# A change to a kernel

A Trainium2 kernel in raw Bass. Each change is traced through the code before it is run; then its result is given, and at the end why.

## The inputs

From the reference program:

~~~python
D_MODEL = 1024
BATCH = 1
SEQ = 1024
DEPTH = 1
RW_HEAD_DIM = 64
RW_WIDTH = D_MODEL // 2
RW_HEADS = RW_WIDTH // RW_HEAD_DIM
RW_DECAY_RANK = 64
RW_ICLR_RANK = 64
RW_GATE_RANK = 128
RW_GN_EPS = 64e-5
RET_QK_DIM = 64
RET_QK_WIDTH = D_MODEL // 2
RET_HEADS = RET_QK_WIDTH // RET_QK_DIM
RET_V_DIM = 2 * RET_QK_DIM
RET_V_WIDTH = RET_HEADS * RET_V_DIM
RET_CHUNK = 128
ROPE_BASE = 10000.0
RET_GN_EPS = 1e-5
D_FF = 2816
CONV_WIDTH = 3
RMS_EPS = 1e-6
RW_SIZES = (RW_WIDTH, RW_WIDTH, RW_WIDTH, RW_DECAY_RANK, RW_ICLR_RANK, RW_GATE_RANK)
RET_SIZES = (RET_QK_WIDTH, RET_QK_WIDTH, RET_V_WIDTH, RET_V_WIDTH)
RW_COLS = sum(RW_SIZES)
RET_COLS = sum(RET_SIZES)
IN_SIZES = (RW_COLS, RET_COLS, D_MODEL, D_MODEL)
IN_COLS = sum(IN_SIZES)
D_MIX = D_MODEL
D_POOL = D_MIX // 2
POOL_WINDOWS = (2, 4, 8, 16)
N_POOL_GROUPS = len(POOL_WINDOWS)
POOL_GROUP = D_POOL // N_POOL_GROUPS
HEAD_DIM = 64
D_ATTN = D_MIX - D_POOL
N_HEADS = D_ATTN // HEAD_DIM
N_KV_HEADS = 2
def setup_inputs(seed=0):
    out = dict(first_inputs(seed))
    for name, value in second_inputs(seed + 1).items():
        if name != "x":
            out[name + "_2"] = value
    return out
def setup_inputs(seed=0):
    import zlib
    import numpy as np
    out = dict(_drawn_inputs(seed))
    spreads = {}
    factors = {'rw_w2': 8.0, 'rw_lnx_b': 8.0, 'ffn_conv_b': 6.138, 'attn_sinks_2': 8.0}
    for name, (base, spread) in spreads.items():
        noise = np.random.default_rng([zlib.crc32(name.encode()), seed]).standard_normal(out[name].shape)
        drawn = base * np.exp(spread * noise) if base else spread * noise
        out[name] = jnp.asarray(drawn.astype(out[name].dtype))
    for name, factor in factors.items():
        out[name] = (out[name] * factor).astype(out[name].dtype)
    return out
~~~

## The kernel

This version passes the check below. Parts that the changes do not touch are left out, as marked.

~~~python
from contextlib import ExitStack
import numpy as np
import concourse.bass as bass
from concourse import mybir
F32 = mybir.dt.float32
F32R = mybir.dt.float32r
I32 = mybir.dt.int32
ALU = mybir.AluOpType
ACT = mybir.ActivationFunctionType
AX_X = mybir.AxisListType.X
P = 128
T = 1024
HALF = 512
D = 1024
KT = D // P
FF = 2816
FT = FF // P
# ... lines 18 to 21 left out
NB = T // P
# ... lines 23 to 29 left out
_n = 0
for _name, _w in (("g_mix_pre", 8), ("g_mix_post", 8), ("g_ffn_pre", 8), ("g_ffn_post", 8), ("g2_pre", 8),
                  ("g2_post", 8), ("mu_low", 2), ("rw", 40), ("conv", 176), ("pscale", 4), ("sinks", 8),
                  ("cdecay", 4), ("invf", 1), ("sgn", 1), ("counts", 60)):
# ... lines 34 to 40 stand in the diff
M_CENT_RET = NMAT
LATER = 10
B_LORA, T_LORA = 0, 0
B_RW, T_RW = 2, 2
RW_B, RW_T = 4 + LATER, 6 + LATER
# ... lines 46 to 59 stand in the diff
    rot_d = nc.dram_tensor("rotary_scratch", [P, 2, T], F32).ap()
    h_d = nc.dram_tensor("h_scratch", [P, KT, T], F32).ap()
    with ExitStack() as ctx:
# ... lines 63 to 71 left out
        whi = sb("whi", [P, 2, 1024], F32R)
        wlo = sb("wlo", [P, 2, 1024], F32R)
# ... lines 74 to 76 left out
        pp = sb("pp", [P, 15])
# ... lines 78 to 80 left out
        sm = sb("sm", [P, 24])
        x_at = base[0]
        xhi = sb("xhi", [P, KT, T], F32R)
        xlo = sb("xlo", [P, KT, T], F32R)
        arena = base[0]
        assert arena + 28 * 4096 <= nc.sbuf_usable_end, (arena + 28 * 4096, nc.sbuf_usable_end)
        def tiles(name, i, shape, dt=F32):
            return at(name, arena + 4096 * i, shape, dt)
        def m(i):
            return mat[:, i, :]
        def many(i, n):
            return m(i).unsqueeze(1).broadcast_to([P, n, P])
        def par_col(name, j=0):
            c = COLS[name] + j
            return prm[:, c:c + 1]
        psg = [ctx.enter_context(nc.psum_tensor(f"psg{b}", [P, T], F32)) for b in range(2)]
        psa = ctx.enter_context(nc.psum_tensor("psa", [P, 2, HALF], F32))
        psb = ctx.enter_context(nc.psum_tensor("psb", [P, 2, HALF], F32))
# ... lines 99 to 102 left out
        def sem(name):
            if name not in sems:
                sems[name] = ctx.enter_context(nc.semaphore(name))
            return sems[name]
        w_landed = [sem("w_landed0"), sem("w_landed1")]
        w_ready = sem("w_ready")
        w_used = sem("w_used")
        g_full = sem("g_full")
        g_free = [sem("g_free0"), sem("g_free1")]
# ... lines 112 to 153 left out
        RVT = tiles("RVT", 22, [P, 2, NB, P])
        RKT, RS = tiles("RKT", 24, [P, NB, P]), tiles("RS", 25, [P, NB, P])
        RP, RC = [tiles("RP0", 26, [P, NB, P]), spare("RP1", 6, [P, NB, P])], tiles("RC", 27, [P, P])
        rraw = [spare("rraw0", 0, [P, 2, T]), tiles("rraw1", 18, [P, 2, T])]
# ... lines 158 to 169 stand in the diff
        dy = at("dy", x_at, [P, KT, T])
        dh = at("dh", x_at + 32768, [P, KT, T])
        fhi, flo = tiles("fhi", 26, [P, 2, HALF], F32R), tiles("flo", 27, [P, 2, HALF], F32R)
        dsq = tiles("dsq", 24, [P, 2, HALF])
        dacc, drstd = tiles("dacc", 25, [P, T]), tiles("drstd", 26, [P, T])
        h2 = tiles("h2", 0, [P, KT, T])
        dsq8 = tiles("dsq8", 8, [P, KT, T])
# ... lines 177 to 195 left out
        def _(sp):
            def stream(first, end, shift):
                with sp.Fori(first // 2, end // 2) as i:
                    for u in range(2):
# ... lines 200 to 207 stand in the diff
            def split_block(i, u, width=D):
                pool.wait_ge(w_landed[u], 16 * i + 16)
                pool.wait_ge(w_used, 2 * i + u + 1)
                pool.sem_inc(go, 1)
                pool.tensor_copy(whi[:, u, 0:width], wraw[:, u, 0:width])
                pool.drain()
                pool.tensor_tensor(wlo[:, u, 0:width], wraw[:, u, 0:width], whi[:, u, 0:width].bitcast(F32),
                                   ALU.subtract).then_inc(w_ready, 1)
            def split_blocks(first, end, width=D):
                with pool.Fori(first // 2, end // 2) as i:
                    for u in range(2):
                        split_block(i, u, width)
            def add_squares(name, sq, acc):
                pool.wait_ge(sem(name + "_sq"), 2)
                pool.tensor_tensor(acc[:, :], sq[:, 0, :], sq[:, 1, :], ALU.add).then_inc(sem(name + "_added"), 2)
                for j in range(2, KT):
                    pool.drain()
                    pool.wait_ge(sem(name + "_sq"), j + 1)
                    pool.tensor_tensor(acc[:, :], acc[:, :], sq[:, j, :], ALU.add).then_inc(sem(name + "_added"), 1)
# ... lines 227 to 229 left out
            pool.sem_inc(sem("a_added"), 2)
            for j in range(KT // 2):
                pool.drain()
                pool.wait_ge(sem("a_sq"), j + 1)
                pool.tensor_tensor(pa_acc[:, :], pa_acc[:, :], pa_sq[:, j % 2, :], ALU.add
# ... lines 235 to 245 stand in the diff
                    pool.sem_inc(go, 1)
                    pool.tensor_tensor(wlo[:, u, :], wraw[:, u, :], whi[:, u, :].bitcast(F32),
                                       ALU.subtract).then_inc(w_ready, 1)
            for u in range(2):
                split_block(B_P2 // 2, u)
            add_squares("h2", dsq8, dacc)
            split_blocks(B_P2 + 2, NBLK)
            for j in BY_POOL:
                pool.wait_ge(sem("y_scaled"), j + 1)
                pool.tensor_tensor(y2[:, j, :], y2[:, j, :], h2[:, j, :], ALU.add).then_inc(sem("y_pool"), 1)
        @block.tensor
        def _(pe):
            pe.sem_inc(w_used, 1)
            def product(n, t, slot, b, use, rhs_hi, rhs_lo, kts=KT, col=0, first=True):
                pe.wait_ge(w_ready, n + 3)
                pe.wait_ge(g_free[b], use + 1)
                for half in range(2):
                    cols = slice(half * HALF, (half + 1) * HALF)
                    for k in range(kts):
                        w_cols = slice(col + k * P, col + (k + 1) * P)
                        mm = pe.matmul(psg[b][:, cols], whi[:, slot, w_cols], rhs_hi(k, cols),
                                       start=(k == 0), stop=False)
                        if first and half == 0 and k == 0:
                            mm.then_inc(w_used, 1)
                        pe.matmul(psg[b][:, cols], whi[:, slot, w_cols], rhs_lo(k, cols), start=False, stop=False)
                        mm = pe.matmul(psg[b][:, cols], wlo[:, slot, w_cols], rhs_hi(k, cols),
                                       start=False, stop=(k == kts - 1))
                mm.then_inc(g_full, 1)
            def x_h(k, cols):
                return xhi[:, k, cols]
            def x_l(k, cols):
# ... lines 277 to 282 left out
            def streamed(b0, t0, split, before, early=0, late=None):
                def feature(u, k, begins=False):
                    for half in range(2):
                        cols = slice(half * HALF, (half + 1) * HALF)
                        w_cols = slice(k * P, (k + 1) * P)
                        mm = pe.matmul(psg[u][:, cols], whi[:, u, w_cols], xhi[:, k, cols], start=(k == 0), stop=False)
                        if begins and half == 0:
                            mm.then_inc(w_used, 1)
                        pe.matmul(psg[u][:, cols], whi[:, u, w_cols], xlo[:, k, cols], start=False, stop=False)
                        mm = pe.matmul(psg[u][:, cols], wlo[:, u, w_cols], xhi[:, k, cols],
                                       start=False, stop=(k == KT - 1))
                    if k == KT - 1:
                        mm.then_inc(g_full, 1)
                def ready(u):
                    pe.wait_ge(w_ready, b0 + u + 3)
                    pe.wait_ge(g_free[u], t0 // 2 + 1)
                ready(0)
                for k in range(KT):
                    pe.wait_ge(split, before + k + 1)
                    feature(0, k, begins=(k == 0))
                    j = k - (KT - early)
                    if j >= 0:
                        if j == 0:
                            ready(1)
                        feature(1, j)
                if not early:
                    ready(1)
                for k in range(early, KT):
                    if late and k == KT - 2:
                        pe.wait_ge(sem(late[0] + "_added"), KT)
                        token_sums(late[1]).then_inc(sem("norm_tot"), 1)
                    feature(1, k, begins=(k == early))
                if late:
                    pe.wait_ge(sem("norm_exp"), NORM[late[0]] + 1)
                    spread(late[2]).then_inc(sem("norm_rep"), 1)
            def token_sums(src, head_cols=False):
                w_sum = m(M_BLK)[:, CH - 1:CH + 1] if head_cols else pp[:, 14:15]
                n = 2 if head_cols else 1
                for c in range(NB):
                    mm = pe.matmul(psa[:, 0, n * c:n * c + n], src[:, c * P:c * P + P], w_sum, start=True, stop=True)
                return mm
# ... lines 324 to 329 stand in the diff
                token_sums(acc).then_inc(sem("norm_tot"), 1)
                pe.wait_ge(sem("norm_exp"), NORM[name] + 1)
                spread(rstd).then_inc(sem("norm_rep"), 1)
            pe.wait_ge(consts_in, 16)
            norm_factor(pa_acc, pa_rstd, "a")
            streamed(B_LORA, T_LORA, sem("norm_split"), 0, early=4)
            with pe.Fori(0, PAIRS) as i:
                def later_products():
                    for f in range(LATER):
                        j = 6 + f
                        pe.wait_ge(w_ready, B_RW + RW_B * i + 4 + f + 3)
                        pe.wait_ge(g_free[j % 2], 8 * i + j // 2 + 2)
                        slot, ps = f % 2, psg[j % 2]
                        for half in range(2):
                            cols = slice(half * HALF, (half + 1) * HALF)
                            for k in range(KT):
                                w_cols = slice(k * P, (k + 1) * P)
# ... lines 347 to 505 left out
            def branch_products():
                for j in range(KT):
# ... lines 508 to 512 left out
                        pe.wait_ge(sem("op_split"), SPLIT_BEFORE["yrw"] + PAIRS)
                    for half in range(2):
                        cols = slice(half * HALF, (half + 1) * HALF)
                        for k in range(PAIRS):
                            w_cols = slice(k * P, (k + 1) * P)
# ... lines 518 to 609 left out
            def plain(b0, t0, pairs, first=0):
                with pe.Fori(first, pairs) as i:
                    for u in range(2):
# ... lines 613 to 623 stand in the diff
                pe.wait_ge(sem("f_split"), done + 1)
                for j in range(KT):
                    w_cols = slice(j * P, j * P + P)
                    if after_copy:
                        pe.wait_ge(sem("down_out"), j + 1)
                    mm = pe.matmul(banks[j], whi[:, u, w_cols], fhi[:, u, :], start=start, stop=False)
                    if j == 0:
                        mm.then_inc(w_used, 1)
# ... lines 632 to 634 left out
            pe.wait_ge(g_free[0], T_P2 // 2 + 1)
            pe.wait_ge(g_free[1], T_P2 // 2 + 1)
            for half in range(2):
                n0, k0 = B_DOWN + half * FT, half * FT
                down(n0, k0, 0, True, False, after_copy=(half == 1))
                down(n0 + 1, k0 + 1, 1, False, False)
                with pe.Fori(1, FT // 2 - 1) as i:
                    for u in range(2):
                        down(n0 + 2 * i + u, k0 + 2 * i + u, u, False, False)
                down(n0 + FT - 2, k0 + FT - 2, 0, False, False)
# ... lines 645 to 651 stand in the diff
                if g < 3:
                    pool_product(g + 1, 0)
                pe.wait_ge(sem("pw_in"), 16 * g + 16)
                pe.wait_ge(sem("pooled"), g + 1)
                for half in range(2):
                    mm = pe.matmul(psa[:, half, :], pw[:, :], pu[:, half * HALF:(half + 1) * HALF],
# ... lines 658 to 668 left out
            def query_gate(p):
                for u in range(2):
                    pe.wait_ge(w_ready, B_P2 + 10 + 2 * p + u + 3)
                    pe.wait_ge(g_free[u], T_P2 // 2 + 5 + p + 1)
                    for half in range(2):
                        cols = slice(half * HALF, (half + 1) * HALF)
                        for k in range(KT):
                            w_cols = slice(k * P, (k + 1) * P)
# ... lines 677 to 731 left out
            streamed(B_O2, T_O2, sem("op_split"), SPLIT_BEFORE["cat"])
# ... lines 733 to 735 left out
        def _(v):
            tt, ts, stt = v.tensor_tensor, v.tensor_scalar, v.scalar_tensor_tensor
            MUL, ADD, SUB = ALU.mult, ALU.add, ALU.subtract
            v.sem_inc(g_free[0], 1)
            v.sem_inc(g_free[1], 1)
            def start_sum(name, acc):
                v.memset(acc[:, :], 0.0)
                v.sem_inc(sem(name + "_added"), 2)
            def root(name, rstd):
                v.wait_ge(sem("norm_tot"), NORM[name] + 1)
                ts(sm[:, 0:NB], psa[:, 0, 0:NB], 1.0 / D, 1e-6, MUL, ADD).then_inc(sem("norm_ms"), 1)
                v.wait_ge(sem("norm_sd"), NORM[name] + 1)
                v.reciprocal(sm[:, 0:NB], sm[:, 0:NB])
# ... lines 749 to 755 stand in the diff
                v.drain()
                v.tensor_copy(TM[:, :].rearrange("p (n c) -> p n c", c=CH),
                              sm[:, 0:16].unsqueeze(2).broadcast_to([P, 16, CH])).then_inc(sem("hd_exp"), 1)
                v.wait_ge(sem("hd_rep"), n)
            def split_normed(name, src, gain, rstd, tmp):
                for j in range(KT + 1):
# ... lines 762 to 764 left out
                    if j:
                        v.wait_ge(sem("norm_high"), j)
                        tt(xlo[:, j - 1, :], tmp[:, (j - 1) % 2, :], xhi[:, j - 1, :].bitcast(F32), SUB
                           ).then_inc(sem("norm_split"), 1)
                    v.drain()
            def split_low(name, src, hi, lo, n):
                for j in range(n):
                    v.wait_ge(sem("op_high"), SPLIT_BEFORE[name] + j + 1)
                    tt(lo[:, j, :], src[:, j, :], hi[:, j, :].bitcast(F32), SUB).then_inc(sem("op_split"), 1)
# ... lines 774 to 918 left out
            def by_token(t):
                return t[:, :].rearrange("p (n c) -> p n c", c=P)
# ... lines 921 to 948 left out
            for p in range(PAIRS):
# ... lines 950 to 964 left out
                for h in range(2):
                    cols = slice(NB * h, NB * h + NB)
                    v.wait_ge(sem("rgn_sum"), 2 * p + h + 1)
                    ts(sm[:, cols], psa[:, 0, 0:NB], 1.0 / P, 1e-5, MUL, ADD).then_inc(sem("rgn_ms"), 1)
# ... lines 969 to 974 left out
                    tt(RGS[:, h, :], RGS[:, h, :], flat(psa), MUL)
                    v.drain()
                    tt(yret[:, 2 * p + h, :], flat(psb) if h == 0 else psg[1][:, :], RGS[:, h, :], MUL
                       ).then_inc(sem("yret_done"), 1)
# ... lines 979 to 1001 stand in the diff
                        stt(y[:, j, :], y[:, j, :], par_col(gain, j), flat(psa), MUL, MUL)
                        v.drain()
                        tt(h[:, j, :], x[:, j, :], y[:, j, :], ADD).then_inc(sem("res_h"), 1)
                    if j:
# ... lines 1006 to 1028 stand in the diff
                    v.wait_ge(sem("cv_a"), 2 * i + u + 1)
                    stt(buf[:, 0, 1:T], buf[:, 1, 0:T - 1], cp[:, 4 * u + 1:4 * u + 2], buf[:, 0, 1:T], MUL, ADD)
                    v.drain()
                    stt(buf[:, 0, 2:T], buf[:, 1, 0:T - 2], cp[:, 4 * u:4 * u + 1], buf[:, 0, 2:T], MUL, ADD
                        ).then_inc(sem("cv_taps"), 1)
                v.drain()
                v.wait_ge(sem("gelu"), i + 1)
                tt(ff[:, bass.ds(i, 1), :].rearrange("p a t -> p (a t)"), fg[:, 0, :], fv[:, 0, :], MUL
                   ).then_inc(sem("f_done"), 1)
            def hidden_low(half, i, u):
                cols = slice(half * HALF, (half + 1) * HALF)
                v.wait_ge(sem("f_h"), half * FT + 2 * i + u + 1)
                tt(flo[:, u, :], ff[:, bass.ds(2 * i + u, 1), cols].rearrange("p a t -> p (a t)"),
                   fhi[:, u, :].bitcast(F32), SUB).then_inc(sem("f_split"), 1)
            def down_square(half, j):
                v.drain()
# ... lines 1045 to 1051 stand in the diff
            with v.Fori(1, FT // 2) as i:
                for u in range(2):
                    hidden_low(0, i, u)
            for n in range(2 + KT):
                hidden_low(1, n // 2, n % 2)
                if n >= 2:
                    down_square(0, n - 2)
            with v.Fori(1 + KT // 2, FT // 2) as i:
                for u in range(2):
                    hidden_low(1, i, u)
# ... lines 1062 to 1069 stand in the diff
                v.wait_ge(g_full, T_P2 + 2 * g + 1)
                tt(pu[:, :], psg[0][:, :], rs2[:, :], MUL).then_inc(g_free[0], 1)
                v.drain()
                src, dst = pu, ps2
                for k in range(g + 1):
# ... lines 1075 to 1078 left out
                    src, dst = dst, (ps4 if dst is ps2 else ps2)
# ... lines 1080 to 1107 left out
            for n in range(4 * PAIRS):
# ... lines 1109 to 1151 left out
                tt(pr[:, :, :], pr[:, :, :], sm[:, 20:24].unsqueeze(2).broadcast_to([P, 4, 256]), MUL
                   ).then_inc(sem("ap_ready"), 1)
            gated(4 * PAIRS - 1)
            split_low("cat", cat, xhi, xlo, KT)
            start_sum("fin", q2acc)
# ... lines 1157 to 1163 stand in the diff
                stt(y2[:, j, :], y2[:, j, :], par_col("g2_post", j), flat(psa), MUL, MUL).then_inc(sem("y_scaled"), 1)
                if j not in BY_POOL:
                    v.drain()
                    tt(y2[:, j, :], y2[:, j, :], h2[:, j, :], ADD).then_inc(sem("y_done"), 1)
        @block.scalar
        def _(s):
            act = s.activation
            SIG, SQ, CP, IDN, SQRT, EXP = ACT.Sigmoid, ACT.Square, ACT.Copy, ACT.Identity, ACT.Sqrt, ACT.Exp
            def root(name):
                s.wait_ge(sem("norm_ms"), NORM[name] + 1)
                act(sm[:, 0:NB], sm[:, 0:NB], SQRT).then_inc(sem("norm_sd"), 1)
            def split_squares(name, before, src, gain, sq):
                for j in range(KT):
                    s.wait_ge(sem("res_h"), before + j + 1)
                    act(xhi[:, j, :], src[:, j, :], IDN, scale=par_col(gain, j)).then_inc(sem("norm_high"), 1)
                    act(sq[:, j, :], src[:, j, :], SQ).then_inc(sem(name + "_sq"), 1)
# ... lines 1180 to 1182 left out
                    act(xhi[:, j, :], tmp[:, j % 2, :], CP).then_inc(sem("norm_high"), 1)
            def high(name, src, hi, n):
                for j in range(n):
                    act(hi[:, j, :], src[:, j, :], CP).then_inc(sem("op_high"), 1)
# ... lines 1187 to 1287 left out
            def load_queries_keys(p):
                s.dma_start(RTAB[:, p % 2, :, :], ret_tab[p]).then_inc(sem("ret_in"), 16)
                for parts in ((slice(1, 2), slice(0, 1)) if p == 0 else (slice(0, 2),)):
# ... lines 1291 to 1293 left out
                    for q in range(4):
                        dst, src = q * 32, (q ^ 1) * 32
# ... lines 1296 to 1336 left out
            for p in range(PAIRS):
# ... lines 1338 to 1355 left out
                act(sm[:, NB:2 * NB], sm[:, NB:2 * NB], SQRT).then_inc(sem("rgn_sd"), 1)
# ... lines 1357 to 1360 left out
            for b in range(2):
                s.sem_inc(g_free[b], PAIRS)
            s.wait_ge(sem("yret_done"), KT)
# ... lines 1364 to 1381 stand in the diff
                        s.wait_ge(sem(name + "_added"), 2 * i + u + 1)
                        s.wait_ge(g_full, t0 + 2 * i + u + 1)
                        s.sem_inc(go, 1)
# ... lines 1385 to 1394 stand in the diff
                s.wait_ge(sem("cp_ready"), i + 1)
                s.wait_ge(g_free[0], T_UP // 2 + 2 + i)
                act(fg[:, 0, :], fg[:, 1, :], IDN, scale=cp[:, 2:3], bias=cp[:, 3:4]).then_inc(sem("cv_a"), 1)
            def value(i):
                s.wait_ge(g_free[1], T_UP // 2 + 2 + i)
                act(fv[:, 0, :], fv[:, 1, :], IDN, scale=cp[:, 6:7], bias=cp[:, 7:8]).then_inc(sem("cv_a"), 1)
                s.wait_ge(sem("cv_taps"), 2 * i + 1)
                act(fg[:, 0, :], fg[:, 0, :], ACT.Gelu_apprx_tanh).then_inc(sem("gelu"), 1)
            def hidden_high(half, i, u):
                s.wait_ge(sem("f_used"), half * FT + 2 * i + u + 1)
                s.sem_inc(go, 1)
                cols = slice(half * HALF, (half + 1) * HALF)
# ... lines 1407 to 1429 left out
            s.wait_ge(sem("f_done"), FT + 1)
            s.dma_start(dh[:, :, :], h_d).then_inc(sem("res_in"), 16)
# ... lines 1432 to 1445 left out
            for n in range(2, 2 + KT):
# ... lines 1447 to 1449 left out
                act(dsq[:, n % 2, :], dy[:, n - 2, 0:HALF], SQ).then_inc(sem("down_sq"), 1)
# ... lines 1451 to 1454 left out
            s.wait_ge(sem("f_used"), 2 * FT + 2)
            for j in range(KT):
                s.wait_ge(sem("down_added"), KT + j + 1)
                act(dy[:, j, HALF:T], banks[j], CP)
# ... lines 1459 to 1465 stand in the diff
                    s.wait_ge(sem("pool_done"), g)
                    s.dma_start(pw[:, :], pool_w[g]).then_inc(sem("pw_in"), 16)
                s.wait_ge(g_free[1], T_P2 // 2 + g + 2)
                act(pgs[:, :], pgt[:, :], SIG).then_inc(sem("pg_sig"), 1)
            s.wait_ge(sem("kv_zero"), 1)
            s.wait_ge(g_free[0], T_P2 // 2 + 6)
# ... lines 1472 to 1475 left out
            act(vt2[:, 1:, :], psb[:].rearrange("p a (b c) -> p (a b) c", c=P), CP).then_inc(sem("v2_ready"), 1)
# ... lines 1477 to 1555 left out
def kernel(**inputs):
# ... lines 1557 to 1570 left out
    down = f["ffn_w_down"][0].reshape(FT, P, D)
# ... lines 1572 to 1628 left out
~~~

## The check

Each version is built for the chip and then run in the instruction-level simulator with its race detector on. The run must end, and the outputs must be finite and agree with the reference within bounds. A version can fail by a data race, a semaphore race, a deadlock, NaN or inf, wrong values, a read of memory that it has not written, or a refusal by the build. The simulator fills memory that was never written with NaN and refuses most reads of bytes that still belong to an earlier tile.

## Change 1, to the kernel above

~~~diff
--- before.py
+++ after.py
@@ -34,7 +34,8 @@
     COLS[_name] = _n
     _n += _w
 NPAR = _n
-NORM = {n: i for i, n in enumerate(("a", "out", "pre", "down", "h2", "fin"))}
+NORM = {n: i for i, n in enumerate(("a", "out0", "out1", "pre", "down", "h2", "fin"))}
+REPS = {n: i + (n in ("down", "h2", "fin")) for n, i in NORM.items()}
 SPLIT_BEFORE = {"yrw": 0, "yret": 4, "merged": 12, "cat": 20}
 M_ID, M_CENT, M_BLK, M_STRICT, M_INCL, M_LOW0T, M_LVL = 0, 1, 2, 3, 4, 5, 6
 NMAT = M_LVL + LEVELS
@@ -46,14 +47,15 @@
 B_BRW, T_BRW = B_RW + RW_B * PAIRS, T_RW + RW_T * PAIRS
 B_MRG, T_MRG = B_BRW + KT, T_BRW + KT
 B_OUT, T_OUT = B_MRG + KT, T_MRG + KT
-B_UP, T_UP = B_OUT + 8, T_OUT + 8
-B_DOWN = B_UP + 2 * FT
+B_UP, T_UP = B_OUT + 2 * KT, T_OUT + 2 * KT
+AGAIN = 4
+B_DOWN = B_UP + AGAIN + 2 * FT
 B_P2, T_P2 = B_DOWN + 2 * FT, T_UP + 2 * FT
 B_O2, T_O2 = B_P2 + 18, T_P2 + 18
 NBLK = B_O2 + 8
 S_GRW, S_GRET, S_BRW = 24, 32, 40
 BY_POOL = (0, 2, 4)
-NSTORED = NBLK - FT
+NSTORED = NBLK - FT - KT - AGAIN
 def build(nc, xt, pos, w, par, mats, ret_tab, att_bias, pool_w, out):
     later_d = nc.dram_tensor("later_scratch", [48, P, T], F32).ap()
     yrw_d = nc.dram_tensor("yrw_scratch", [P, PAIRS, T], F32).ap()
@@ -158,12 +160,14 @@
         rswp = spare("rswp", 2, [P, 2, T])
         RE = [spare("RE0", 4, [P, T]), spare("RE1", 7, [P, T])]
         RTAB = spare("RTAB", 5, [P, 2, 4, P])
-        mgr, mgt, mbr = tiles("mgr", 8, [P, 2, T]), tiles("mgt", 10, [P, 2, T]), tiles("mbr", 12, [P, 2, T])
-        merged = tiles("merged", 0, [P, KT, T])
-        oy = tiles("oy", 8, [P, KT, T])
-        osq = tiles("osq", 16, [P, 2, T])
-        oacc, orstd = tiles("oacc", 18, [P, T]), tiles("orstd", 19, [P, T])
-        oh = tiles("oh", 20, [P, KT, T])
+        mgr, mgt, mbr = tiles("mgr", 24, [P, 2, T]), tiles("mgt", 26, [P, 2, T]), tiles("mbr", 8, [P, 2, T])
+        merged, mlo = tiles("merged", 0, [P, 2, KT, HALF]), tiles("mlo", 0, [P, 2, KT, HALF], F32R)
+        mhi = tiles("mhi", 16, [P, 2, KT, HALF], F32R)
+        oy = tiles("oy", 8, [P, 2, KT, HALF])
+        osq = [tiles("osq0", 14, [P, 2, HALF]), tiles("osq1", 0, [P, 2, HALF])]
+        osum = [tiles("osum0", 15, [P, 2, HALF]), tiles("osum1", 1, [P, 2, HALF])]
+        oh = [tiles("oh0", 24, [P, KT, HALF]), tiles("oh1", 16, [P, KT, HALF])]
+        pacc, prstd = tiles("pacc", 2, [P, T]), tiles("prstd", 3, [P, T])
         ff = tiles("ff", 0, [P, FT, T])
         frs = tiles("frs", 27, [P, T])
         fg, fv = tiles("fg", 22, [P, 2, T]), tiles("fv", 24, [P, 2, T])
@@ -200,8 +204,10 @@
                         sp.wait_ge(w_ready, 2 * i + u + 1)
                         sp.dma_start(wraw[:, u, :], w[bass.ds(2 * i + u - shift, 1)].rearrange("n p c -> p (n c)")
                                      ).then_inc(w_landed[u], 16)
-            stream(0, B_DOWN + FT, 0)
-            stream(B_DOWN + FT, NBLK, FT)
+            stream(0, B_OUT + KT, 0)
+            stream(B_OUT + KT, B_UP + AGAIN, KT)
+            stream(B_UP + AGAIN, B_DOWN + FT, KT + AGAIN)
+            stream(B_DOWN + FT, NBLK, KT + AGAIN + FT)
         @block.gpsimd
         def _(pool):
             pool.sem_inc(w_ready, 2)
@@ -235,11 +241,7 @@
                                    ).then_inc(sem("a_added"), 1)
             split_blocks(0, B_BRW)
             split_blocks(B_BRW, B_MRG, PAIRS * P)
-            split_blocks(B_MRG, B_UP)
-            for u in range(2):
-                split_block(B_UP // 2, u)
-            add_squares("pre", oy, oacc)
-            split_blocks(B_UP + 2, B_DOWN)
+            split_blocks(B_MRG, B_DOWN)
             with pool.Fori(0, FT) as i:
                 for u in range(2):
                     pool.wait_ge(sem("w_high"), 2 * i + u + 1)
@@ -324,6 +326,24 @@
             def spread(src):
                 for c in range(NB):
                     mm = pe.transpose(psa[:, c // 4, (c % 4) * P:(c % 4 + 1) * P], src[:, c * P:c * P + P], m(M_ID))
+                return mm
+            def half_sums(h):
+                for c in range(NB // 2):
+                    mm = pe.matmul(psa[:, h, c:c + 1], osum[h][:, 0, c * P:c * P + P], pp[:, 14:15],
+                                   start=True, stop=True)
+                mm.then_inc(sem("norm_tot"), 1)
+            def half_spread(h, src):
+                for c in range(NB // 2):
+                    mm = pe.transpose(psa[:, h, c * P:c * P + P], src[:, c * P:c * P + P], m(M_ID))
+                mm.then_inc(sem("norm_rep"), 1)
+            def half_block(dst, slot, ks, rhs_hi, rhs_lo, begins=0):
+                for k in ks:
+                    w_cols = slice(k * P, (k + 1) * P)
+                    mm = pe.matmul(dst, whi[:, slot, w_cols], rhs_hi(k), start=(k == 0), stop=False)
+                    if k == begins:
+                        mm.then_inc(w_used, 1)
+                    pe.matmul(dst, whi[:, slot, w_cols], rhs_lo(k), start=False, stop=False)
+                    mm = pe.matmul(dst, wlo[:, slot, w_cols], rhs_hi(k), start=False, stop=(k == KT - 1))
                 return mm
             def norm_factor(acc, rstd, name, adds=KT):
                 pe.wait_ge(sem(name + "_added"), adds + 2)
@@ -613,11 +633,77 @@
                         product(b0 + 2 * i + u, t0 + u, u, u, t0 // 2 + i, x_h, x_l)
             streamed(B_MRG, T_MRG, sem("op_split"), SPLIT_BEFORE["yret"])
             plain(B_MRG, T_MRG, KT // 2, 1)
-            streamed(B_OUT, T_OUT, sem("op_split"), SPLIT_BEFORE["merged"])
-            plain(B_OUT, T_OUT, KT // 2, 1)
-            norm_factor(oacc, orstd, "out")
-            streamed(B_UP, T_UP, sem("norm_split"), KT, early=4, late=("pre", oacc, orstd))
-            plain(B_UP, T_UP, FT, 1)
+            def out_dst(n):
+                return psg[n % 2][:, (n // 2 % 2) * HALF:(n // 2 % 2 + 1) * HALF]
+            def out_ready(n):
+                pe.wait_ge(w_ready, B_OUT + n + 3)
+                pe.wait_ge(g_free[n % 2], T_OUT // 2 + 1 + max(0, n // 2 - 1))
+            def out_block(n, ks=range(KT), begins=0):
+                h = n // KT
+                mm = half_block(out_dst(n), n % 2, ks, lambda k: mhi[:, h, k, :], lambda k: mlo[:, h, k, :], begins)
+                if ks[-1] == KT - 1:
+                    mm.then_inc(g_full, 1)
+            out_ready(0)
+            for k in range(KT):
+                pe.wait_ge(sem("op_split"), SPLIT_BEFORE["merged"] + k + 1)
+                out_block(0, (k,))
+                if k == 0:
+                    out_ready(1)
+                out_block(1, (k,), begins=KT - 1)
+            for n in range(2, KT + 1):
+                out_ready(n)
+                out_block(n)
+            pe.wait_ge(sem("out_added"), KT)
+            half_sums(0)
+            out_ready(KT + 1)
+            out_block(KT + 1)
+            pe.wait_ge(sem("norm_exp"), NORM["out0"] + 1)
+            half_spread(0, osum[0][:, 1, :])
+            for n in range(KT + 2, 2 * KT):
+                out_ready(n)
+                out_block(n)
+            first = [psg[0][:, 0:HALF], psg[1][:, 0:HALF], psb[:, 0, :], psb[:, 1, :],
+                     psg[0][:, HALF:T], psg[1][:, HALF:T], psa[:, 0, :], psa[:, 1, :]]
+            def up_block(n, ks=range(KT)):
+                cols = slice(n // AGAIN * HALF, (n // AGAIN + 1) * HALF)
+                return half_block(first[n], n % 2, ks, lambda k: xhi[:, k, cols], lambda k: xlo[:, k, cols])
+            pe.wait_ge(w_ready, B_UP + 3)
+            pe.wait_ge(g_free[0], T_UP // 2 + 1)
+            pe.wait_ge(sem("norm_split"), 2 * KT)
+            up_block(0, range(KT // 2))
+            pe.wait_ge(sem("out_added"), 2 * KT)
+            half_sums(1)
+            up_block(0, range(KT // 2, KT))
+            pe.wait_ge(sem("norm_exp"), NORM["out1"] + 1)
+            half_spread(1, osum[1][:, 1, :])
+            pe.wait_ge(g_free[1], T_UP // 2 + 1)
+            for n in range(1, AGAIN):
+                pe.wait_ge(w_ready, B_UP + n + 3)
+                up_block(n)
+            pe.wait_ge(w_ready, B_UP + AGAIN + 3)
+            for k in range(KT):
+                pe.wait_ge(sem("norm_split"), 2 * KT + k + 1)
+                mm = up_block(AGAIN, (k,))
+            mm.then_inc(g_full, 1)
+            pe.wait_ge(w_ready, B_UP + AGAIN + 1 + 3)
+            up_block(AGAIN + 1).then_inc(g_full, 1)
+            pe.wait_ge(sem("pre_added"), 2 * KT)
+            for c in range(NB):
+                mm = pe.matmul(psa[:, 1, c:c + 1], pacc[:, c * P:c * P + P], pp[:, 14:15], start=True, stop=True)
+            mm.then_inc(sem("norm_tot"), 1)
+            pe.wait_ge(w_ready, B_UP + AGAIN + 2 + 3)
+            up_block(AGAIN + 2, range(KT // 2))
+            pe.wait_ge(sem("norm_exp"), NORM["pre"] + 1)
+            half_spread(1, prstd[:, 0:HALF])
+            up_block(AGAIN + 2, range(KT // 2, KT)).then_inc(g_full, 1)
+            pe.wait_ge(sem("pre_added"), 2 * KT + 1)
+            half_spread(1, prstd[:, HALF:T])
+            pe.wait_ge(w_ready, B_UP + AGAIN + 3 + 3)
+            pe.wait_ge(sem("f_done"), 1)
+            up_block(AGAIN + 3).then_inc(g_full, 1)
+            for u in range(2):
+                product(B_UP + AGAIN + 4 + u, T_UP + 4 + u, u, u, T_UP // 2 + 1, x_h, x_l)
+            plain(B_UP + AGAIN, T_UP, FT, 3)
             banks = [psg[0][:, 0:HALF], psg[0][:, HALF:T], psg[1][:, 0:HALF], psg[1][:, HALF:T]] + bank
             def down(n, done, u, start, stop, after_copy=False):
                 pe.wait_ge(w_ready, n + 3)
@@ -645,7 +731,7 @@
                 down(n0 + FT - 1, k0 + FT - 1, 1, False, True)
             pe.wait_ge(sem("down_sq"), 2 * KT)
             norm_factor(dacc, drstd, "down", 2 * KT)
-            streamed(B_P2, T_P2, sem("norm_split"), 2 * KT, early=4, late=("h2", dacc, drstd))
+            streamed(B_P2, T_P2, sem("norm_split"), 3 * KT, early=4, late=("h2", dacc, drstd))
             def pool_product(g, u):
                 product(B_P2 + 2 * g + u, T_P2 + 2 * g + u, u, u, T_P2 // 2 + g, x_h, x_l)
             for g in range(4):
@@ -749,7 +835,7 @@
                 v.drain()
                 v.tensor_copy(rstd[:, :].rearrange("p (n c) -> p n c", c=P),
                               sm[:, 0:NB].unsqueeze(2).broadcast_to([P, NB, P])).then_inc(sem("norm_exp"), 1)
-                v.wait_ge(sem("norm_rep"), NORM[name] + 1)
+                v.wait_ge(sem("norm_rep"), REPS[name] + 1)
             def head_factor(n):
                 v.wait_ge(sem("hd_sd"), n)
                 v.reciprocal(sm[:, 0:16], sm[:, 0:16])
@@ -979,23 +1065,24 @@
                 if p + 1 < PAIRS:
                     decay_queries(p + 1)
             split_low("yret", yret, xhi, xlo, KT)
+            def merged_low(j):
+                v.wait_ge(sem("op_high"), SPLIT_BEFORE["merged"] + j + 1)
+                tt(mlo[:, :, j, :], merged[:, :, j, :], mhi[:, :, j, :].bitcast(F32), SUB
+                   ).then_inc(sem("op_split"), 1)
+            def by_half(t):
+                return t.rearrange("p (a c) -> p a c", a=2)
             v.sem_inc(sem("mg_done"), 2)
-            with v.Fori(0, KT // 2) as i:
-                for u in range(2):
-                    v.wait_ge(sem("mg_sig"), 2 * i + u + 1)
-                    tt(mgr[:, u, :], mgr[:, u, :], mbr[:, u, :], MUL)
-                    v.wait_ge(g_full, T_MRG + 2 * i + u + 1)
-                    tt(mgt[:, u, :], mgt[:, u, :], psg[u][:, :], MUL).then_inc(g_free[u], 1)
-                    v.drain()
-                    tt(merged[:, bass.ds(2 * i + u, 1), :].rearrange("p a t -> p (a t)"), mgr[:, u, :], mgt[:, u, :],
-                       ADD).then_inc(sem("mg_done"), 1)
-            split_low("merged", merged, xhi, xlo, KT)
-            start_sum("out", oacc)
-            with v.Fori(0, KT // 2) as i:
-                for u in range(2):
-                    v.drain()
-                    v.wait_ge(sem("tile_sq"), 2 * i + u + 1)
-                    tt(oacc[:, :], oacc[:, :], osq[:, u, :], ADD).then_inc(sem("out_added"), 1)
+            for j in range(KT):
+                u = j % 2
+                v.wait_ge(sem("mg_sig"), j + 1)
+                tt(mgr[:, u, :], mgr[:, u, :], mbr[:, u, :], MUL)
+                if j:
+                    merged_low(j - 1)
+                v.wait_ge(g_full, T_MRG + j + 1)
+                tt(mgt[:, u, :], mgt[:, u, :], psg[u][:, :], MUL).then_inc(g_free[u], 1)
+                v.drain()
+                tt(merged[:, :, j, :], by_half(mgr[:, u, :]), by_half(mgt[:, u, :]), ADD).then_inc(sem("mg_done"), 1)
+            merged_low(KT - 1)
             def residual(y, gain, x, h, next_gain, nth):
                 for j in range(KT + 1):
                     if j < KT:
@@ -1006,23 +1093,94 @@
                         v.wait_ge(sem("norm_high"), KT * nth + j)
                         stt(xlo[:, j - 1, :], h[:, j - 1, :], par_col(next_gain, j - 1),
                             xhi[:, j - 1, :].bitcast(F32), MUL, SUB).then_inc(sem("norm_split"), 1)
+            def half_cols(h):
+                return slice(h * HALF, (h + 1) * HALF)
+            def half_root(name, h):
+                v.wait_ge(sem("norm_tot"), NORM[name] + 1)
+                ts(sm[:, 0:4], psa[:, h, 0:4], 1.0 / D, 1e-6, MUL, ADD).then_inc(sem("norm_ms"), 1)
+                v.wait_ge(sem("norm_sd"), NORM[name] + 1)
+                v.reciprocal(sm[:, 0:4], sm[:, 0:4])
+                v.drain()
+                v.tensor_copy(osum[h][:, 1, :].rearrange("p (n c) -> p n c", c=P),
+                              sm[:, 0:4].unsqueeze(2).broadcast_to([P, 4, P])).then_inc(sem("norm_exp"), 1)
+                v.wait_ge(sem("norm_rep"), REPS[name] + 1)
+            def out_square(n):
+                h, j = n // KT, n % KT
+                v.wait_ge(sem("tile_sq"), n + 1)
+                if j == 0:
+                    v.tensor_copy(osum[h][:, 0, :], osq[h][:, 0, :]).then_inc(sem("out_added"), 1)
+                else:
+                    v.drain()
+                    tt(osum[h][:, 0, :], osum[h][:, 0, :], osq[h][:, j % 2, :], ADD).then_inc(sem("out_added"), 1)
+            def out_low(h, j):
+                v.wait_ge(sem("norm_high"), KT + h * KT + j + 1)
+                stt(xlo[:, j, half_cols(h)], oh[h][:, j, :], par_col("g_ffn_pre", j),
+                    xhi[:, j, half_cols(h)].bitcast(F32), MUL, SUB).then_inc(sem("norm_split"), 1)
+            def out_residual(h, j):
+                stt(oy[:, h, j, :], oy[:, h, j, :], par_col("g_mix_post", j), psa[:, h, :], MUL, MUL)
+                v.drain()
+                tt(oh[h][:, j, :], oh[h][:, j, :], oy[:, h, j, :], ADD).then_inc(sem("res_h"), 1)
+                if j:
+                    out_low(h, j - 1)
+            def pre_square(h, j):
+                acc = pacc[:, half_cols(h)]
+                v.wait_ge(sem("pre_sq"), h * KT + j + 1)
+                if j == 1:
+                    tt(acc, oy[:, h, 0, :], oy[:, h, 1, :], ADD).then_inc(sem("pre_added"), 2)
+                elif j:
+                    v.drain()
+                    tt(acc, acc, oy[:, h, j, :], ADD).then_inc(sem("pre_added"), 1)
             def late_factor(name, rstd, out):
                 root(name, rstd)
                 v.tensor_copy(out[:, :], flat(psa))
                 v.drain()
-            root("out", orstd)
             v.wait_ge(sem("res_in"), 16)
-            residual(oy, "g_mix_post", oh, oh, "g_ffn_pre", 1)
-            v.wait_ge(sem("h_stored"), 16)
-            late_factor("pre", orstd, frs)
-            v.sem_inc(sem("f_done"), 1)
-            def hidden(i, between=None):
+            for n in range(KT):
+                out_square(n)
+            half_root("out0", 0)
+            out_square(KT)
+            for j in range(KT):
+                out_residual(0, j)
+                if j in (1, 4, 7):
+                    out_square(KT + 1 + j // 3)
+            out_low(0, KT - 1)
+            for j in range(KT):
+                pre_square(0, j)
+                if j in (2, 5):
+                    out_square(KT + 4 + j // 3)
+            for n in (6, 7):
+                out_square(KT + n)
+            half_root("out1", 1)
+            v.wait_ge(sem("res_in"), 32)
+            for j in range(KT):
+                out_residual(1, j)
+            out_low(1, KT - 1)
+            for j in range(KT):
+                pre_square(1, j)
+            v.wait_ge(sem("norm_tot"), NORM["pre"] + 1)
+            ts(sm[:, 0:NB], psa[:, 1, 0:NB], 1.0 / D, 1e-6, MUL, ADD).then_inc(sem("norm_ms"), 1)
+            v.wait_ge(sem("norm_sd"), NORM["pre"] + 1)
+            v.reciprocal(sm[:, 0:NB], sm[:, 0:NB])
+            v.drain()
+            v.tensor_copy(by_token(prstd), sm[:, 0:NB].unsqueeze(2).broadcast_to([P, NB, P])
+                          ).then_inc(sem("norm_exp"), 1)
+            v.wait_ge(sem("h_stored"), 32)
+            v.wait_ge(sem("norm_rep"), REPS["pre"] + 1)
+            v.tensor_copy(frs[:, 0:HALF], psa[:, 1, :]).then_inc(sem("pre_added"), 1)
+            v.wait_ge(sem("norm_rep"), REPS["pre"] + 2)
+            v.tensor_copy(frs[:, HALF:T], psa[:, 1, :]).then_inc(sem("f_done"), 1)
+            v.drain()
+            def hidden(i, between=None, by_halves=False):
                 v.drain()
                 v.tensor_copy(cp[:, :], prm[:, bass.ds(COLS["conv"] + 8 * i, 8)]).then_inc(sem("cp_ready"), 1)
                 v.drain()
                 for u, buf in enumerate((fg, fv)):
                     v.wait_ge(g_full, T_UP + 2 * i + u + 1)
-                    tt(buf[:, 1, :], psg[u][:, :], frs[:, :], MUL).then_inc(g_free[u], 1)
+                    if by_halves:
+                        tt(buf[:, 1, 0:HALF], psb[:, u, :], frs[:, 0:HALF], MUL)
+                        tt(buf[:, 1, HALF:T], psa[:, u, :], frs[:, HALF:T], MUL).then_inc(g_free[u], 1)
+                    else:
+                        tt(buf[:, 1, :], psg[u][:, :], frs[:, :], MUL).then_inc(g_free[u], 1)
                 if between:
                     between()
                 for u, buf in enumerate((fg, fv)):
@@ -1045,7 +1203,9 @@
                 v.wait_ge(sem("down_sq"), half * KT + j + 1)
                 cols = slice(half * HALF, (half + 1) * HALF)
                 tt(dacc[:, cols], dacc[:, cols], dsq[:, j % 2, :], ADD).then_inc(sem("down_added"), 1)
-            with v.Fori(0, FT - 1) as i:
+            hidden(0)
+            hidden(1, by_halves=True)
+            with v.Fori(2, FT - 1) as i:
                 hidden(i)
             hidden(FT - 1, between=lambda: (v.drain(), hidden_low(0, 0, 0), hidden_low(0, 0, 1)))
             start_sum("down", dacc)
@@ -1062,8 +1222,8 @@
             for j in range(KT):
                 down_square(1, j)
             root("down", drstd)
-            v.wait_ge(sem("res_in"), 32)
-            residual(dy, "g_ffn_post", dh, h2, "g2_pre", 2)
+            v.wait_ge(sem("res_in"), 48)
+            residual(dy, "g_ffn_post", dh, h2, "g2_pre", 3)
             late_factor("h2", drstd, rs2)
             for g in range(4):
                 win = 2 ** (g + 1)
@@ -1157,7 +1317,7 @@
             with v.Fori(0, KT // 2) as i:
                 for u in range(2):
                     v.drain()
-                    v.wait_ge(sem("tile_sq"), KT + 2 * i + u + 1)
+                    v.wait_ge(sem("tile_sq"), 2 * KT + 2 * i + u + 1)
                     tt(q2acc[:, :], q2acc[:, :], q2sq[:, u, :], ADD).then_inc(sem("fin_added"), 1)
             root("fin", q2rstd)
             for j in range(KT):
@@ -1364,18 +1524,21 @@
             high("yret", yret, xhi, KT)
             for b in range(2):
                 s.wait_ge(sem(f"stored{b}"), 80 * PAIRS + 16 + 16 * PAIRS)
-            with s.Fori(0, KT // 2) as i:
-                for u in range(2):
-                    s.wait_ge(sem("mg_done"), 2 * i + u + 1)
-                    for buf, row in ((mgr, S_GRW), (mgt, S_GRET), (mbr, S_BRW)):
-                        s.dma_start(buf[:, u, :], later_d[bass.ds(row + 2 * i + u, 1)].rearrange("a p t -> (a p) t")
-                                    ).then_inc(sem(f"mg_in{u}"), 16)
-                    s.wait_ge(sem(f"mg_in{u}"), 48 * i + 48)
-                    act(mgr[:, u, :], mgr[:, u, :], SIG)
-                    act(mgt[:, u, :], mgt[:, u, :], SIG).then_inc(sem("mg_sig"), 1)
-            s.wait_ge(sem("mg_done"), KT + 2)
-            s.dma_start(oh[:, :, :], xt).then_inc(sem("res_in"), 16)
-            high("merged", merged, xhi, KT)
+            def merged_high(j):
+                s.wait_ge(sem("mg_done"), j + 3)
+                act(mhi[:, :, j, :], merged[:, :, j, :], CP).then_inc(sem("op_high"), 1)
+            for j in range(KT):
+                u = j % 2
+                s.wait_ge(sem("mg_done"), j + 1)
+                for buf, row in ((mgr, S_GRW), (mgt, S_GRET), (mbr, S_BRW)):
+                    s.dma_start(buf[:, u, :], later_d[row + j]).then_inc(sem(f"mg_in{u}"), 16)
+                s.wait_ge(sem(f"mg_in{u}"), 48 * (j // 2) + 48)
+                act(mgr[:, u, :], mgr[:, u, :], SIG)
+                act(mgt[:, u, :], mgt[:, u, :], SIG).then_inc(sem("mg_sig"), 1)
+                if j:
+                    merged_high(j - 1)
+            merged_high(KT - 1)
+            s.dma_start(oh[0][:, :, :], xt[:, :, 0:HALF]).then_inc(sem("res_in"), 16)
             def evacuate(t0, name, y, sq):
                 with s.Fori(0, KT // 2) as i:
                     for u in range(2):
@@ -1385,10 +1548,40 @@
                         act(sq[:, u, :], psg[u][:, :], SQ).then_inc(sem("tile_sq"), 1)
                         act(y[:, bass.ds(2 * i + u, 1), :].rearrange("p a t -> p (a t)"), psg[u][:, :], CP
                             ).then_inc(g_free[u], 1)
-            evacuate(T_OUT, "out", oy, osq)
-            root("out")
-            split_squares("pre", 0, oh, "g_ffn_pre", oy)
-            s.dma_start(h_d, oh[:, :, :]).then_inc(sem("h_stored"), 16)
+            def evacuate_half(n):
+                h, j = n // KT, n % KT
+                src = psg[n % 2][:, (n // 2 % 2) * HALF:(n // 2 % 2 + 1) * HALF]
+                s.wait_ge(g_full, T_OUT + n + 1)
+                if j > 1:
+                    s.wait_ge(sem("out_added"), n - 1)
+                act(osq[h][:, j % 2, :], src, SQ).then_inc(sem("tile_sq"), 1)
+                act(oy[:, h, j, :], src, CP).then_inc(g_free[n % 2], 1)
+            def half_squares(h, j):
+                s.wait_ge(sem("res_h"), h * KT + j + 1)
+                act(xhi[:, j, h * HALF:(h + 1) * HALF], oh[h][:, j, :], IDN, scale=par_col("g_ffn_pre", j)
+                    ).then_inc(sem("norm_high"), 1)
+                act(oy[:, h, j, :], oh[h][:, j, :], SQ).then_inc(sem("pre_sq"), 1)
+            def half_root(name):
+                s.wait_ge(sem("norm_ms"), NORM[name] + 1)
+                act(sm[:, 0:4], sm[:, 0:4], SQRT).then_inc(sem("norm_sd"), 1)
+            for n in range(KT):
+                evacuate_half(n)
+            s.wait_ge(sem("out_added"), KT)
+            s.dma_start(oh[1][:, :, :], xt[:, :, HALF:T]).then_inc(sem("res_in"), 16)
+            evacuate_half(KT)
+            half_root("out0")
+            evacuate_half(KT + 1)
+            for j in range(KT):
+                half_squares(0, j)
+                if j in (1, 4, 7):
+                    evacuate_half(KT + 2 + j // 3)
+            s.dma_start(h_d[:, :, 0:HALF], oh[0][:, :, :]).then_inc(sem("h_stored"), 16)
+            for n in (5, 6, 7):
+                evacuate_half(KT + n)
+            half_root("out1")
+            for j in range(KT):
+                half_squares(1, j)
+            s.dma_start(h_d[:, :, HALF:T], oh[1][:, :, :]).then_inc(sem("h_stored"), 16)
             root("pre")
             def gate(i):
                 s.wait_ge(sem("f_done"), i + 1)
@@ -1459,7 +1652,7 @@
                 act(dsq[:, j % 2, :], banks[j], SQ).then_inc(sem("down_sq"), 1)
             root("down")
             s.dma_start(pw[:, :], pool_w[0]).then_inc(sem("pw_in"), 16)
-            split_squares("h2", KT, h2, "g2_pre", dsq8)
+            split_squares("h2", 2 * KT, h2, "g2_pre", dsq8)
             root("h2")
             for g in range(4):
                 if g:
~~~

### Trace

1. The hunks in diff order.
 - NORM gains "out0" and "out1", and REPS is new. B_OUT and T_OUT grow to 16 blocks, AGAIN=4 is added, and NSTORED changes.
 - Arena: mgr 24, mgt 26, mbr 8, merged/mlo 0, mhi 16, oy 8, osq 14 and 0, osum 15 and 1, oh 24 and 16, pacc 2, prstd 3.
 - The weight stream has new shifts. Pool loses `add_squares("pre")`.
 - PE gains half_sums, half_spread, half_block, the out loop and the up prologue in psg, psb and psa.
 - Vector and scalar get the merge by halves, half residuals, half squares, moved counts (norm_split, res_h, res_in, tile_sq) and `hidden(1, by_halves=True)`.

2. Block numbers: B_MRG=66, B_OUT=74, B_UP=90, B_DOWN=138, B_P2=182, NBLK=208. T_MRG=74, T_OUT=82, T_UP=98, T_P2=142. Stored blocks: 208-22-8-4=174. Streams: 74..81 read w[74..81]; 82..89 with shift 8 read them again; 90..93 read w[82..85]; 94..137 with shift 12 read w[82..125]; 138..159 read w[126..147]; 160 with shift 34 reads w[126]; 207 reads w[173]. All boundaries are even. The indices fit.

3. Does w_used protect a slot during interleaving? Pool writes block n after w_used n+1. out_block(0) increments at k=0, which releases block 75. out_block(1) has `begins=KT - 1`, so its increment comes at k=7, after block 74's last matmul. Block 76 therefore cannot overwrite slot 0 early. `out_ready(1)` stands after block 0's k=0, so it does not block. Each up_block increments once, at k=0, split ones included.

4. Counts on psg. At T_OUT g_free is 42 each. out_ready gives n=2: 42 (other bank half), n=4: 43 (needs n=0 evacuated), n=8: 45 (n=4 evacuated), n=15: 48 (n=11 evacuated). Eight evacuations per psg give 50 = T_UP//2+1. hidden(0) gives 51, which `product(..., T_UP // 2 + 1, ...)` awaits; plain with i=3 awaits 53, after hidden(2). The end is 72 = T_P2//2+1. g_full in up: 4+2+38=44, as T_P2 needs.

5. Merge loop. Scalar trip j waits mg_done j+1, raises mg_sig to j+1, then merged_high(j-1) waits j+2. Vector has 2+j by then, and its merged_low(j-1) waits op_high 12+j. For j=1: mg_sig 2, mg_done 3, op_high 13, all reachable; for j=7 likewise. mlo overwrites merged at identical addresses, after scalar has read it. mg_done's first 2 comes from a sequencer increment: vector's last yret write is complete, since split_low waits on op_high, which scalar raises only after yret_done. The DMA into 24..27 replaces RKT, RS, RP0 and RC, whose use precedes yret_done. yret's own slots are left out; mbr at 8 lies where mgr lay.

6. Arena aliases, 4096 bytes a slot.
 - oh0 (24..27) loads after mg_done 10, so mgr and mgt are read.
 - oh1 (16..19) overlays mhi half 0; its load waits out_added 8, hence g_full 90, hence PE past n=7. Half 1 of mhi is 20..23.
 - osq1 and osum1 (0, 1) overlay mlo half 0; evacuate_half(8) waits for g_full 91.
 - oy half 1 covers 12..15. Its j=4 hits osq0 and waits out_added 11. Its j=6 hits osum0 and waits g_full 97, after PE issued half_spread(0) between n=9 and n=10; matmuls complete in program order by the Trainium skill's TensorE page.
 - pacc and prstd (2, 3) are written after norm_rep 2, past all half 0 reads.

7. Could scalar and vector block each other? Scalar evac n with j>1 waits out_added n-1.
 - First: n=2 waits 1.
 - Middle: evac 10, after half_squares(0,1), waits 9, from out_square(8) before the residuals. evac 11 at j=4 waits 10, from out_square(9) at vector j=1. evac 12 at j=7 waits 11, from vector j=4. Vector j=4 asks tile_sq 11, raised by evac 10; j=7 asks 12, raised by evac 11.
 - Last: out_square(12) and (13) sit in pre_square j=2 and 5; evac 13, 14 and 15 wait 12, 13 and 14.
 
 out_low(0,j-1) needs norm_high 8+j, from half_squares(0,j-1), whose res_h is already given. No cycle appears.

8. PE side: half_sums(0) after n=8 needs out_added 8, and half_spread(0) needs norm_exp 2, which needs scalar's half_root after evac 8; that needs g_full 91, already raised. Before half_sums(1) PE waits g_free[0] 50 (evac 14, independent of PE by then) and norm_split 16. It closes.

9. Do the psa banks collide? The Trainium skill's PSUM page makes simultaneous access by two engines to one bank and quadrant an error. Bank psa 0: vector's residual reads end before pre_added 16, awaited before up_block(6). Bank psa 1: half_sums(1), read, norm_exp, spread, residual reads; the eight sums wait pre_added 16 (8 per half: 2+6). The first prstd spread waits norm_exp 4, the second waits pre_added 17, given by the frs copy itself. up_block(7) waits f_done 1, given by the second copy. hidden(1) u=0 reads psb 0 and psa 0 while PE may write psa 1: different banks. A start on psa 1 clears only that bank's bits, so the split group in psa 0 keeps accumulating, as that page gives the zero region.

10. norm_rep: a 1, out0 2, out1 3, pre 4 and 5, down 6, h2 7, fin 8. REPS+1 gives 1, 2, 3, 4 (+2 is 5), 6, 7, 8. norm_split before P2: 8+16=24=3*KT; norm_high in residual nth=3 is 24+j; res_h 16; tile_sq 16; res_in 48. The two x loads share res_in, but the second is issued after out_added 8, and vector passed res_in 16 before its first out_square. h_stored is awaited only at the full 32.

11. Values: osum sums eight squares per token, scaled by 1/D, transposed back to a row factor. up n and n+4 use the same weights on the two token halves; psg 0 pairs n=0 and 4, psb 0/psa 0 pairs n=2 and 6, matching hidden(1). frs at 27 overlays oh0 and is written after h_stored 32; `v.drain()` precedes its use. The ff slots start after both prstd spreads. oacc, orstd and the old oh are gone; whether left-out lines name them is not visible.

12. Same-engine vector chains: stt on oy, drain, tt on oh; out_low reads oh after the round trip through scalar; out_square drains before every add, its first being a copy. Each vector operation takes at most one PSUM tensor, and no Pool operation touches PSUM.

13. No fault was found. The riskiest new access is the double use of psa bank 1 for the pre factor and then up_block(7), closed by `pe.wait_ge(sem("f_done"), 1)`, with the oh1 load over mhi next, closed by out_added KT. The forecast is a pass, with the remaining doubt in left-out tile placements.

Verdict before the run: it passes the check (chance of passing: 84 in 100).

### Result

The version passed the check. It also gave the right result on a Trainium2 chip.

## Why change 1 passed

A near version failed with a semaphore race:

~~~text
SemaphoreRace: DVE (I-6882) waits for semaphore $225 res_in >= 16, which can be met by Activation (I-8550) (incremented it to 16) and also by Activation (I-8581) (incremented it to 32): on hardware the wait may pass after either.
~~~

From that version to this one:

~~~diff
--- before.py
+++ after.py
@@ -1135,9 +1135,9 @@
                 v.tensor_copy(out[:, :], flat(psa))
                 v.drain()
+            v.wait_ge(sem("res_in"), 16)
             for n in range(KT):
                 out_square(n)
             half_root("out0", 0)
             out_square(KT)
-            v.wait_ge(sem("res_in"), 16)
             for j in range(KT):
                 out_residual(0, j)
@@ -1567,6 +1567,6 @@
             for n in range(KT):
                 evacuate_half(n)
+            s.wait_ge(sem("out_added"), KT)
             s.dma_start(oh[1][:, :, :], xt[:, :, HALF:T]).then_inc(sem("res_in"), 16)
-            s.wait_ge(sem("out_added"), KT)
             evacuate_half(KT)
             half_root("out0")
~~~

The easiest place to break was `res_in`, which two loads of `xt` raise: `oh[0]` to 16 and `oh[1]` to 32. Vector now runs `v.wait_ge(sem("res_in"), 16)` before any `out_square`. Scalar's `evacuate_half(2)` waits for `out_added` 1, which only `out_square(0)` gives, and the second load stands after `evacuate_half(7)`. The second increment therefore cannot start until vector has passed its wait.

In the near version the wait stood after `out_square(KT)`. By then vector had raised `out_added` past the 6 that scalar needed to reach the second load, so that load could be issued while vector was still short of the wait. The message names this: DVE I-6882 can be met by Activation I-8550 at 16 or by I-8581 at 32.

The rule comes from the message. The Trainium skill's DMA page adds the hardware reason: two DMAs in flight on one semaphore can fill a count before the first has fully landed.

By the code, moving vector's wait is what orders the pair. Scalar's `s.wait_ge(sem("out_added"), KT)` moved above the load would not have done so with the old vector position. Either move alone was not run. The later waits for 32 and 48 are full totals at their points.

The trace in hindsight. The forecast was right. Step 10 decided it: it places the second load after `out_added` 8 and vector's wait before its first `out_square`, which is exactly the ordering the near version lacked. Step 13 ranks `psa` bank 1 and the `oh1` load over `mhi` as riskiest and does not list `res_in`, though step 10 had closed it. For the `oh1` overlay, `evacuate_half(7)` already waits for `g_full` 90, so step 6's order holds without the `out_added` wait too. Steps 5 and 11 left open the slots of `yret` and possible left-out uses of removed names; the pass settles both for this build and simulation, and the chip's right result agrees.

To carry over. When one load is split into two that raise the same semaphore, check that the waiter passes the first count before anything it signals can let the second load be issued, or that the second load is issued only after the first has landed; a wait moved below those signals loses the first of these orders.
